# A change to a kernel

A Trainium2 kernel in raw Bass. Each change is traced through the code before it is run; then its result is given, and at the end why.

## The inputs

From the reference program:

~~~python
D_MODEL = 1024
BATCH = 1
SEQ = 256
DEPTH = 2
D_FF = 2816
FFN_RES_SCALE = 0.5
RMS_EPS = 1e-6
PLE_DIM = 256
QBLK = 128
A_HEADS = 8
A_KV_HEADS = 2
A_GROUP = A_HEADS // A_KV_HEADS
A_HEAD_DIM = 64
WINDOW = 128
B_HEADS = 8
B_Q_LORA = 256
B_KV_LORA = 128
B_NOPE_DIM = 64
B_ROPE_DIM = 32
B_V_DIM = 64
ROPE_THETA = 10000.0
C_HEADS = 16
C_HEAD_DIM = 64
FORGET_BIAS_CENTER = 3.0
N_EVEN = (DEPTH + 1) // 2
N_ODD = DEPTH // 2
EVEN_IN_SPLITS = (A_HEADS * A_HEAD_DIM, A_KV_HEADS * A_HEAD_DIM, A_KV_HEADS * A_HEAD_DIM, B_Q_LORA, B_KV_LORA, B_ROPE_DIM)
EVEN_IN_DIM = A_HEADS * A_HEAD_DIM + 2 * A_KV_HEADS * A_HEAD_DIM + B_Q_LORA + B_KV_LORA + B_ROPE_DIM
EVEN_MIX_DIM = A_HEADS * A_HEAD_DIM + B_HEADS * B_V_DIM
ODD_MIX_DIM = C_HEADS * C_HEAD_DIM
ODD_IN_DIM = 3 * ODD_MIX_DIM + C_HEADS
DEPTH_2 = 1
N_MEM = 256
EPS = 1e-6
NEG = -1e30
MOBA_HEADS = 8
MOBA_HD = 64
MOBA_WIDTH = MOBA_HEADS * MOBA_HD
MOBA_BLOCK = 256
MOBA_TOPK = 3
Q_CHUNK = 128
GMLP_GROUPS = 8
def setup_inputs(seed=0):
    out = dict(first_inputs(seed))
    for name, value in second_inputs(seed + 1).items():
        if name != "x":
            out[name + "_2"] = value
    return out
def setup_inputs(seed=0):
    import zlib
    import numpy as np
    out = dict(_drawn_inputs(seed))
    spreads = {}
    factors = {'ple_norm': 2.811,
     'ev_sinks': 3.7,
     'ev_cq_norm': 4.412,
     'ev_ckv_norm': 3.123,
     'norm_mix_g_2': 4.866,
     'gmlp_norm_g_2': 8.0,
     'norm_xa_g_2': 8.0,
     'norm_mem_g_2': 8.0,
     'norm_ffn_g_2': 30.88,
     'final_g_2': 31.968}
    for name, (base, spread) in spreads.items():
        noise = np.random.default_rng([zlib.crc32(name.encode()), seed]).standard_normal(out[name].shape)
        drawn = base * np.exp(spread * noise) if base else spread * noise
        out[name] = __import__('jax').numpy.asarray(drawn.astype(out[name].dtype))
    for name, factor in factors.items():
        out[name] = (out[name] * factor).astype(out[name].dtype)
    return out
~~~

## The kernel

This version passes the check below. Parts that the changes do not touch are left out, as marked.

~~~python
from contextlib import ExitStack
import concourse.bass as bass
from concourse import mybir
import numpy as np
F32 = mybir.dt.float32
F32R = mybir.dt.float32r
U32 = mybir.dt.uint32
BF16 = mybir.dt.bfloat16
ACT = mybir.ActivationFunctionType
ALU = mybir.AluOpType
AX = mybir.AxisListType.X
P = 128
T, D = 256, 1024
NT, KC = T // P, D // P
BLK, UB = 512, 4
# ... lines 16 to 32 left out
RING = 3
LEAD = 2
# ... lines 35 to 37 left out
def stream_plan():
    ffn = NFC * 3
    plan = []
    for l in range(DEPTH):
        plan.append((f"ffa{l}", ffn))
        if l == 0:
            plan += [("ev_in", 6), ("uq", 1), ("ukv", 1), ("ev_out", units(D, D))]
        else:
            plan += [("od_in", units(D, 3 * D)), ("od_out", units(D, D))]
        plan += [(f"ffb{l}", ffn), (f"ple_proj{l}", 1), (f"ple_gate{l}", units(D, D))]
    plan += [("in2", units(D, 4608)), ("moba", units(512, D)), ("gmlp", units(512, D)),
             ("xkv", units(D, D)), ("out2", units(D, D)), ("xq", units(D, 512)), ("xo", units(512, D)),
             ("peer_q", units(D, 2048)), ("peer", NKEYS // EC * 4)]
    return plan
N_UNITS = sum(n for _, n in stream_plan())
# ... lines 53 to 58 left out
GAINS, N_GAINS = columns(
    [(f"{n}{l}", KC) for l in range(DEPTH) for n in ("ffa", "mix", "ffb", "ple")]
# ... lines 61 to 90 left out
    def mark(self, *name):
        self.count += 1
        self.value[name] = self.count
        return self.sem, 1
# ... lines 95 to 105 left out
def build(nc, a, stop=None):
    with ExitStack() as ctx:
# ... lines 108 to 111 left out
        pe_done, act_done = Signal(sem("pe_done")), Signal(sem("act_done"))
        dve_done, pool_done = Signal(sem("dve_done")), Signal(sem("pool_done"))
        unit_loaded = [sem(f"unit_loaded{i}") for i in range(RING)]
# ... lines 115 to 124 left out
        raw = sb("raw", [RING, UB, BLK])
        w_hi, w_lo = sb("w_hi", [RING, UB, BLK], F32R), sb("w_lo", [RING, UB, BLK], F32R)
# ... lines 127 to 164 left out
        def f32(ap):
            return ap.bitcast(F32)
        ident = const("ident")
        last_gained = gated[:, 2:4, :].rearrange("p a b -> p (a b)")
        junk = gated[:, :, :].rearrange("p a b -> p (a b)")
        n_soon = CONSTS["trig_b"][0]
        first, at = {}, 0
        for name, n in stream_plan():
            first[name] = at
            at += n
        stored = list(range(N_UNITS))
        for l in range(DEPTH):
            p0 = first[f"ple_proj{l}"]
            stored[p0:p0 + 5] = [p0 + 4] + list(range(p0, p0 + 4))
        e0 = first["ev_in"]
        stored[e0:e0 + 6] = [e0 + 2, e0 + 3, e0 + 4, e0 + 5, e0, e0 + 1]
        g0, m0 = first["gmlp"], first["xkv"]
        stored[g0:g0 + 2], stored[m0:m0 + 2] = [m0, m0 + 1], [g0, g0 + 1]
        CROSSED = ("ffa1", "od_in", "in2")
        for n in CROSSED:
# ... lines 185 to 195 stand in the diff
        def split_hi(act, u):
            if u < N_UNITS and u not in plain:
                act.wait_ge(unit_loaded[u % RING], 16 * (u // RING + 1))
# ... lines 199 to 209 stand in the diff
            for b in range(UB):
                sp.dma_start(raw[:, u, b, :], unit[:, b, :]).then_inc(chunk_loaded[u][b], 16)
                if b == 0 and meanwhile:
                    meanwhile()
        def split_hi_chunk(act, u, b):
            act.wait_ge(chunk_loaded[u][b], 16)
            act.activation(w_hi[:, u, b, :], raw[:, u, b, :], ACT.Copy).then_inc(*act_done.mark("w_hi", u, b))
            if b == UB - 1:
                act_done.also("w_hi", u)
        def split_lo_chunk(dve, u, b):
            dve.wait_ge(*act_done["w_hi", u, b])
            dve.tensor_tensor(w_lo[:, u, b, :], raw[:, u, b, :], f32(w_hi[:, u, b, :]),
                              ALU.subtract).then_inc(*dve_done.mark("w_lo", u, b))
            if b == UB - 1:
# ... lines 224 to 230 stand in the diff
            pe.matmul(out, hi, w_lo[:, s, b, 0:width], start=False, stop=False)
            return pe.matmul(out, lo, w_hi[:, s, b, 0:width], start=False, stop=stop)
        def transpose_to(pe, out, src):
            return pe.transpose(out, src, ident[0:src.shape[0], 0:src.shape[0]])
        def wait_h(e, prev, half):
            if prev is None:
                e.wait_ge(x_loaded[half], 16)
            else:
                e.wait_ge(*dve_done["h", prev, half])
        def tensor_lift(pe, key, src, k0, chunks, b):
            for k in range(k0, min(k0 + 2, chunks)):
                for t in range(NT):
                    at = (k - k0) * T + t * P
                    last = transpose_to(pe, bank[b][:, at:at + P], src(t, k))
            last.then_inc(*pe_done.mark("lift", key, k0))
        def scalar_lift(act, key, k0, chunks, b, gain_of, hi):
            act.wait_ge(*pe_done["lift", key, k0])
            for k in range(k0, min(k0 + 2, chunks)):
                act.activation(hi[:, k, :], bank[b][:, (k - k0) * T:(k - k0 + 1) * T], ACT.Copy,
                               scale=gain_of(k) if gain_of else 1.0).then_inc(*act_done.mark("lift_hi", key, k))
            act_done.also("lift_hi", key, k0)
        def vector_lift(dve, key, k0, chunks, b, gain_of, hi, lo):
            dve.wait_ge(*act_done["lift_hi", key, k0])
            for k in range(k0, min(k0 + 2, chunks)):
                part = bank[b][:, (k - k0) * T:(k - k0 + 1) * T]
                if gain_of:
                    dve.scalar_tensor_tensor(lo[:, k, :], part, gain_of(k), f32(hi[:, k, :]), ALU.mult,
                                             ALU.subtract).then_inc(*dve_done.mark("lift_lo", key, k))
                else:
                    dve.tensor_tensor(lo[:, k, :], part, f32(hi[:, k, :]),
                                      ALU.subtract).then_inc(*dve_done.mark("lift_lo", key, k))
# ... lines 262 to 268 left out
        def tensor_first(pe):
            for k in range(UB):
# ... lines 271 to 274 left out
                last.then_inc(*pe_done.mark("lift", "ffa0", k))
        def scalar_first(act):
            for k in range(UB):
                act.wait_ge(*pe_done["lift", "ffa0", k])
                act.activation(x_hi[:, k, :], first_lift(k), ACT.Copy,
                               scale=gain("ffa0", k)).then_inc(*act_done.mark("lift_hi", "ffa0", k))
                split_hi_chunk(act, 0, k)
        def vector_first(dve):
            for k in range(UB):
                dve.wait_ge(*act_done["lift_hi", "ffa0", k])
                dve.scalar_tensor_tensor(x_lo[:, k, :], first_lift(k), gain("ffa0", k), f32(x_hi[:, k, :]), ALU.mult,
                                         ALU.subtract).then_inc(*dve_done.mark("lift_lo", "ffa0", k))
                split_lo_chunk(dve, 0, k)
        def scalar_first_rest(act):
            wait_h(act, None, 1)
            scalar_squares(act, "ffa0", h_tile, D, 0)
            for k in (4, 6):
                scalar_lift(act, "ffa0", k, KC, k // 2, lambda k: gain("ffa0", k), x_hi)
# ... lines 293 to 295 left out
            act.wait_ge(*pool_done["rstd", "ffa0"])
        def vector_first_rest(dve):
            vector_mean(dve, "ffa0", D, 0)
            for k in (4, 6):
                vector_lift(dve, "ffa0", k, KC, k // 2, lambda k: gain("ffa0", k), x_hi, x_lo)
# ... lines 301 to 303 left out
            dve.wait_ge(*pool_done["rstd", "ffa0"])
        def wait_first(pe, k):
            if k < UB or k % 2 == 0:
                pe.wait_ge(*act_done["lift_hi", "ffa0", k])
                pe.wait_ge(*dve_done["lift_lo", "ffa0", k])
            pe.wait_ge(*act_done["w_hi", k // UB, k % UB])
            pe.wait_ge(*dve_done["w_lo", k // UB, k % UB])
# ... lines 311 to 320 left out
        def pool_root(pool, key, col):
            pool.wait_ge(*dve_done["mean", key])
            pool.tensor_tensor(small[:, col + 4:col + 6], small[:, col + 2:col + 4], const("power"),
                               ALU.pow).then_inc(*pool_done.mark("rstd", key))
# ... lines 325 to 328 left out
        def scalar_normed(act, key, part, name, prev, banks=(6, 7, 2, 3)):
            for i in (0, 1):
                scalar_lift(act, key, 4 * part + 2 * i, KC, banks[2 * part + i], lambda k: gain(name, k), x_hi)
            if part:
                wait_h(act, prev, 1)
                scalar_squares(act, key, h_tile, D, 0)
                act.wait_ge(*pool_done["rstd", key])
        def vector_normed(dve, key, part, name, banks=(6, 7, 2, 3)):
            for i in (0, 1):
                vector_lift(dve, key, 4 * part + 2 * i, KC, banks[2 * part + i], lambda k: gain(name, k), x_hi, x_lo)
            if part:
                vector_mean(dve, key, D, 0)
                dve.wait_ge(*pool_done["rstd", key])
        def crossed(i):
            return {1: 2, 2: 1}.get(i, i)
        def x_at(first=0):
            return (lambda k: x_hi[:, first + k, :]), (lambda k: x_lo[:, first + k, :])
        def a_at(first=0):
# ... lines 347 to 350 left out
        def tensor_plain_unit(pe, u, operand, ks, pair, width, base, name):
            pe.wait_ge(unit_loaded[u % RING], 16 * (u // RING + 1))
            for t in range(NT):
                for k in ks:
                    last = pe.matmul(bank[pair[t]][:, 0:width], operand(k)[:, t * P:(t + 1) * P],
                                     raw[:, u % RING, base + k - ks[0], 0:width], start=k == ks[0], stop=k == ks[-1])
                last.then_inc(*pe_done.mark("block", *name, t))
            pe_done.also("used", u)
        def tensor_unit(pe, u, operand, chunks, ks, pair, width, base=0, ready=None, between=None, name=None):
            hi, lo = operand
            s = u % RING
# ... lines 362 to 373 left out
        def tensor_to_h(pe, stage, u0, operand, chunks, ready, hand, begun=False):
            for n in range(2):
                pair = ((6, 7) if begun else (4, 5), (0, 1))[n]
                for i, k0 in enumerate(range(0, chunks, UB)):
                    u = u0 + (n * chunks + k0) // UB
# ... lines 379 to 386 left out
        def tensor_begun_rest(pe, stage, u, att, t, c):
# ... lines 388 to 390 left out
            last = product(pe, bank[6 + t][:, :], u % RING, c, BLK, x_hi[:, 4 + c, t * P:(t + 1) * P],
# ... lines 392 to 396 left out
        def tensor_begin(pe, u, att, i):
# ... lines 398 to 401 left out
            last = product(pe, bank[6 + t][:, :], u % RING, k, BLK, a_hi[:, k, t * P:(t + 1) * P], a_lo[:, k, t * P:(t + 1) * P],
# ... lines 403 to 407 left out
        def scalar_to_h(act, u0, chunks, hand, ahead=0):
            last = u0 + 2 * chunks // UB - 1
            for u in range(u0 + ahead, last):
# ... lines 411 to 420 left out
        def ffn_up(n, c):
            return first[n] + (2 * c if c < 2 else 3 * c - 2)
# ... lines 423 to 441 left out
        def tensor_down_half(pe, key, c, half):
            s = ffn_down(key, c) % RING
# ... lines 444 to 462 left out
        def tensor_ffn(pe, n, prev, hand):
            def ready(k):
                (wait_first(pe, k) if n == "ffa0" else wait_lift(pe, n, k))
# ... lines 466 to 476 left out
            for c in range(2, NFC):
                def free(t, c=c):
                    pe.wait_ge(*dve_done["mid", n, 0 if c == 2 else c - 1, t])
                tensor_up_half(pe, n, c, 0, ffn_up(n, c), free=free)
                tensor_back(pe, n, c - 1)
                tensor_up_half(pe, n, c, 1, ffn_up(n, c) + 1)
# ... lines 483 to 496 left out
        def scalar_ffn(act, n, prev, hand):
# ... lines 498 to 507 left out
            if n != "ffa0":
                split_hi(act, ffn_up(n, 0) + LEAD)
# ... lines 510 to 515 left out
            for c in range(1, NFC):
                split_hi(act, ffn_up(n, c) + LEAD)
                if n in CROSSED and c == 1:
                    silu(0)
                split_hi(act, ffn_up(n, c) + 1 + LEAD)
# ... lines 521 to 528 left out
        def vector_ffn(dve, n, prev, hand):
# ... lines 530 to 537 left out
            def lo(c):
# ... lines 539 to 541 left out
                dve.tensor_tensor(to, bank[TR[b]][:, :], f32(a_hi[:, 2 * b:2 * b + 2, :].rearrange("p f t -> p (f t)")),
                                  ALU.subtract).then_inc(*dve_done.mark("a_lo", n, c))
            if n != "ffa0":
                split_lo(dve, ffn_up(n, 0) + LEAD)
# ... lines 546 to 551 left out
            for c in range(1, NFC):
                split_lo(dve, ffn_up(n, c) + LEAD)
                if n in CROSSED and c == 1:
                    both(0)
                split_lo(dve, ffn_up(n, c) + 1 + LEAD)
# ... lines 557 to 575 left out
        def tensor_ple(pe, l, prev, hand):
            key, g0, p0 = f"ple{l}", first[f"ple_gate{l}"], first[f"ple_proj{l}"]
# ... lines 578 to 592 left out
        def scalar_ple_start(act, l, prev):
# ... lines 594 to 596 left out
            scalar_normed(act, f"ple{l}", 0, f"ple{l}", prev, PLE_BANKS)
        def scalar_ple(act, l, prev, hand):
            key, g0, p0 = f"ple{l}", first[f"ple_gate{l}"], first[f"ple_proj{l}"]
# ... lines 600 to 613 left out
        def vector_ple_start(dve, l):
            dve.wait_ge(*act_done["ple_a_hi", l])
            dve.tensor_tensor(a_lo[:, 2:4, :], ple_in, f32(a_hi[:, 2:4, :]),
                              ALU.subtract).then_inc(*dve_done.mark("ple_a_lo", l))
            vector_normed(dve, f"ple{l}", 0, f"ple{l}", PLE_BANKS)
        def vector_ple(dve, l, hand):
            key, g0, p0 = f"ple{l}", first[f"ple_gate{l}"], first[f"ple_proj{l}"]
            def adds(n):
                for t in range(NT):
                    cols = slice(n * BLK, (n + 1) * BLK)
                    dve.wait_ge(*act_done["ple_gate", l, n, t])
                    dve.wait_ge(*pe_done["block", key, "proj", n, t])
                    dve.tensor_tensor(ple_gate[:, t, cols], bank[PROJ_BANKS[n][t]][:, :], ple_gate[:, t, cols],
                                      ALU.mult).then_inc(*dve_done.mark("ple_gated", l, n, t))
                    dve.wait_ge(*dve_done["ple_gated", l, n, t])
                    dve.tensor_tensor(h[:, t, cols], h[:, t, cols], ple_gate[:, t, cols],
                                      ALU.add).then_inc(*dve_done.mark("h", key, n, t))
                dve_done.also("h", key, n)
            split_lo(dve, p0 + LEAD)
            vector_normed(dve, key, 1, key, PLE_BANKS)
            split_lo(dve, g0 + LEAD)
            split_lo(dve, g0 + 1 + LEAD)
            adds(0)
            split_lo(dve, g0 + 2 + LEAD)
            hand()
            adds(1)
            split_lo(dve, g0 + 3 + LEAD)
# ... lines 641 to 647 stand in the diff
            for j in range(i, i + m):
                for t in range(NT):
                    at = (j - i) * T + t * P
                    last = transpose_to(pe, bank[b][0:rows, at:at + P], src(t, j))
            last.then_inc(*pe_done.mark("turn", key, i))
        def turned_out(e, by, key, i, places, b, scale):
            e.wait_ge(*pe_done["turn", key, i])
            for r0, r1, c0, c1, place in places:
                if by == 0:
                    last = e.activation(place, bank[b][r0:r1, c0:c1], ACT.Copy, scale=scale)
                else:
                    last = e.tensor_scalar(place, bank[b][r0:r1, c0:c1], scale, None, ALU.mult)
            last.then_inc(*(act_done, dve_done)[by].mark("turned", key, i))
        def whole(dst, i, m, rows=P):
            return [(0, rows, 0, m * T, dst[0:rows, i:i + m, :].rearrange("p a b -> p (a b)"))]
        def halves(dst, i, m, top, bottom):
            out = []
            for j in range(m):
                out.append((0, 64, j * T, (j + 1) * T, dst[0:64, top(i + j), :]))
                out.append((64, P, j * T, (j + 1) * T, dst[64:P, bottom(i + j), :]))
# ... lines 668 to 679 left out
        class Attention:
# ... lines 681 to 776 left out
            def vector_step(self, dve, s):
# ... lines 778 to 809 left out
                if self.at(s) and sink is not None:
                    dve.wait_ge(*dve_done["low", key, s])
                    dve.tensor_tensor(self.col(3, s), self.col(1, s), sink[:, h0:h0 + 2],
                                      ALU.subtract).then_inc(*dve_done.mark("gap", key, s))
# ... lines 814 to 822 left out
            def vector_out(self, dve, r):
                dve.wait_ge(*act_done["o_hi", self.key, r])
                for hi, lo, psum in self.outs(r):
                    last = dve.tensor_tensor(lo, psum, f32(hi), ALU.subtract)
# ... lines 827 to 840 left out
        def rotate(dve, key, x1, x2, cos, sin, t1, t2):
# ... lines 842 to 848 left out
            dve.tensor_tensor(x1, x1, t2, ALU.subtract).then_inc(*dve_done.mark("rot5", key))
# ... lines 850 to 880 left out
        def tensor_even(pe, prev, hand):
            e0, uq, ukv, o0 = first["ev_in"], first["uq"], first["ukv"], first["ev_out"]
            for at, n in enumerate((1, 2, 0)):
                pair, width = PIN_BANKS[n], (BLK, BLK, 256)[n]
                for i in range(2):
                    u = e0 + 2 * at + i
# ... lines 887 to 914 left out
            for s in range(N_CHAIN):
# ... lines 916 to 920 left out
                if s > N_CHAIN - 6 and s < N_CHAIN - 1:
                    tensor_begun_rest(pe, "mix0", o0 + 1, "B", 0, s - N_CHAIN + 5)
# ... lines 923 to 936 left out
                if BEGIN <= s < BEGIN + 8:
# ... lines 938 to 940 left out
                    tensor_begin(pe, o0, "A", s - BEGIN)
            for c in range(UB):
                tensor_begun_rest(pe, "mix0", o0 + 1, "B", 1, c)
            tensor_to_h(pe, "mix0", o0, mixed_at(), KC, None, hand, begun=True)
# ... lines 945 to 968 left out
        def scalar_even(act, prev, hand):
            e0, o0 = first["ev_in"], first["ev_out"]
            split_hi(act, e0 + LEAD)
            scalar_normed(act, "mix0", 1, "mix0", prev)
            act.wait_ge(*pool_done["cleared", "even"])
            split_hi(act, e0 + 1 + LEAD)
            out_pin(act, 1, 0)
            split_hi(act, e0 + 2 + LEAD)
# ... lines 977 to 979 left out
            split_hi(act, e0 + 3 + LEAD)
# ... lines 981 to 989 left out
            split_hi(act, o0)
            act.wait_ge(*pool_done["rstd", "ckv"])
# ... lines 992 to 996 left out
            for s in range(N_CHAIN):
# ... lines 998 to 1002 left out
                if s == BEGIN:
                    split_hi(act, o0 + 1)
                if s == N_CHAIN - 4:
                    split_hi(act, o0 + LEAD)
            scalar_to_h(act, o0, KC, hand, ahead=1)
        def vector_even(dve, hand):
            e0, o0 = first["ev_in"], first["ev_out"]
            dve.wait_ge(sinks_loaded, 16)
            dve.tensor_scalar(sinks, sinks, -1.0, None, ALU.mult).then_inc(*dve_done.mark("sinks"))
            split_lo(dve, e0 + LEAD)
            vector_normed(dve, "mix0", 1, "mix0")
            dve.wait_ge(*pool_done["cleared", "even"])
            split_lo(dve, e0 + 1 + LEAD)
            out_pin(dve, 1, 1)
            split_lo(dve, e0 + 2 + LEAD)
            vector_mean(dve, "cq", QLORA, 8)
            split_lo(dve, e0 + 3 + LEAD)
# ... lines 1020 to 1032 left out
            dve.wait_ge(*pool_done["rstd", "ckv"])
            out_q(dve, 1, 0)
            turned_out(dve, 1, "qa", 2, turn_qa(2), 3, DA ** -0.5)
            split_lo(dve, o0)
# ... lines 1037 to 1045 left out
            for s in range(N_CHAIN):
# ... lines 1047 to 1051 left out
                if s == BEGIN + 1:
                    split_lo(dve, o0 + 1)
                if s == N_CHAIN - 3:
                    split_lo(dve, o0 + LEAD)
            vector_project_to_h(dve, "mix0", o0, KC, hand, begun=True, ahead=1)
        def pool_even(pool):
            pool.wait_ge(*dve_done["mid", "ffa0", 3, 1])
# ... lines 1059 to 1062 left out
            pool.memset(v_b, 0.0).then_inc(*pool_done.mark("cleared", "even"))
# ... lines 1064 to 1092 left out
        def tensor_odd(pe, prev, hand):
            o0 = first["od_in"]
            def unit(i):
                n, k0, u = i // 2, 4 * (i % 2), o0 + crossed(i)
# ... lines 1097 to 1130 left out
            for s in range(N_CHAIN):
# ... lines 1132 to 1134 left out
                if s > N_CHAIN - 6 and s < N_CHAIN - 1:
                    tensor_begun_rest(pe, "mix1", first["od_out"] + 1, "C1", 0, s - N_CHAIN + 5)
# ... lines 1137 to 1148 left out
                if BEGIN + 1 <= s < BEGIN + 9:
# ... lines 1150 to 1152 left out
                    tensor_begin(pe, first["od_out"], "C0", s - BEGIN - 1)
            for c in range(UB):
                tensor_begun_rest(pe, "mix1", first["od_out"] + 1, "C1", 1, c)
            tensor_to_h(pe, "mix1", first["od_out"], mixed_at(), KC, None, hand, begun=True)
# ... lines 1157 to 1165 left out
        def scalar_odd(act, prev, hand):
            o0 = first["od_in"]
            act.wait_ge(wf_loaded, 16)
            act.activation(f_hi[:, :, :], f_raw, ACT.Copy).then_inc(*act_done.mark("f_hi"))
            split_hi(act, o0 + LEAD)
            scalar_normed(act, "mix1", 1, "mix1", prev, MIX1_BANKS)
            act.wait_ge(*pool_done["cleared", "odd"])
            split_hi(act, o0 + 1 + LEAD)
            split_hi(act, o0 + 2 + LEAD)
# ... lines 1175 to 1179 left out
            split_hi(act, o0 + 3 + LEAD)
            out_c(act, 0, 1)
            split_hi(act, o0 + 4 + LEAD)
            split_hi(act, o0 + 5 + LEAD)
# ... lines 1184 to 1187 left out
            for s in range(N_CHAIN):
                att_c[0].scalar_step(act, s)
                att_c[1].scalar_step(act, s - 8)
                if s < 6:
                    split_hi(act, o0 + 6 + s + LEAD)
# ... lines 1193 to 1197 left out
                if s == N_CHAIN - 4:
                    split_hi(act, first["od_out"] + LEAD)
            scalar_to_h(act, first["od_out"], KC, hand, ahead=1)
        def vector_odd(dve, hand):
            o0 = first["od_in"]
            dve.wait_ge(*act_done["f_hi"])
            dve.tensor_tensor(f_lo[:, :, :], f_raw, f32(f_hi[:, :, :]), ALU.subtract).then_inc(*dve_done.mark("f_lo"))
            split_lo(dve, o0 + LEAD)
            vector_normed(dve, "mix1", 1, "mix1", MIX1_BANKS)
            dve.wait_ge(*pool_done["cleared", "odd"])
            split_lo(dve, o0 + 1 + LEAD)
            split_lo(dve, o0 + 2 + LEAD)
# ... lines 1210 to 1225 left out
            dve.tensor_tensor(lf, z, lf, ALU.subtract).then_inc(*dve_done.mark("forget", "logf"))
            split_lo(dve, o0 + 3 + LEAD)
# ... lines 1228 to 1232 left out
            split_lo(dve, o0 + 4 + LEAD)
            split_lo(dve, o0 + 5 + LEAD)
# ... lines 1235 to 1238 left out
            for s in range(N_CHAIN):
                att_c[1].vector_step(dve, s - 8)
                att_c[0].vector_step(dve, s)
                if s < 6:
                    split_lo(dve, o0 + 6 + s + LEAD)
# ... lines 1244 to 1248 left out
                if s == N_CHAIN - 3:
                    split_lo(dve, first["od_out"] + LEAD)
            vector_project_to_h(dve, "mix1", first["od_out"], KC, hand, begun=True, ahead=1)
        def vector_project_to_h(dve, stage, u0, chunks, hand, begun=False, ahead=0):
            per = chunks // UB
            for i in range(ahead, per):
                split_lo(dve, u0 + i + LEAD)
            vector_to_h(dve, stage, 0, begun)
            for i in range(per - 1):
                split_lo(dve, u0 + per + i + LEAD)
            hand()
            vector_to_h(dve, stage, 1)
            split_lo(dve, u0 + 2 * per - 1 + LEAD)
        def pool_odd(pool):
# ... lines 1263 to 1267 left out
            pool.memset(k_in[:, :, :, DC + 1:], 1.0).then_inc(*pool_done.mark("cleared", "odd"))
# ... lines 1269 to 1314 left out
        def tensor_moba(pe, prev, hand):
            m0, mo, gm, kv, o2 = (first[n] for n in ("in2", "moba", "gmlp", "xkv", "out2"))
# ... lines 1317 to 1339 left out
            def out_part(n, t):
                for c in range(UB):
                    pe.wait_ge(*dve_done["o_lo", "M", UB * t + c])
                    last = product(pe, bank[MB_BANKS[n][t]][:, :], (mo + n) % RING, c, BLK, a_hi[:, c, t * P:(t + 1) * P],
# ... lines 1344 to 1420 left out
        def scalar_moba(act, prev, hand):
            m0, mo, gm, kv, o2 = (first[n] for n in ("in2", "moba", "gmlp", "xkv", "out2"))
# ... lines 1423 to 1436 left out
            act.wait_ge(*pool_done["cleared", "moba"])
# ... lines 1438 to 1467 left out
            act.wait_ge(*pool_done["rstd", "mem"])
# ... lines 1469 to 1486 left out
        def vector_moba(dve, hand):
            m0, mo, gm, kv, o2 = (first[n] for n in ("in2", "moba", "gmlp", "xkv", "out2"))
# ... lines 1489 to 1492 left out
            dve.wait_ge(*pool_done["rstd", "final1"])
# ... lines 1494 to 1499 left out
            dve.wait_ge(*pool_done["rstd", "mix2"])
# ... lines 1501 to 1512 left out
            dve.wait_ge(*pool_done["cleared", "moba"])
# ... lines 1514 to 1528 left out
            dve.wait_ge(*pool_done["rstd", "v"])
# ... lines 1530 to 1562 left out
            dve.wait_ge(*pool_done["rstd", "mem"])
            out_mem(dve, 1, 0)
            for n in range(2):
                split_lo(dve, kv + n + LEAD)
                weigh("mb", D, n)
            split_lo(dve, kv + 2 + LEAD)
            for i in (0, 1):
                vector_lift(dve, "gates", 2 * i, KC, (6, 7)[i], None, x_hi, x_lo)
            split_lo(dve, kv + 3 + LEAD)
            out_mem(dve, 1, 1)
            split_lo(dve, o2 + LEAD)
            for i in (2, 3):
                vector_lift(dve, "gates", 2 * i, KC, (2, 3)[i - 2], None, x_hi, x_lo)
            split_lo(dve, o2 + 1 + LEAD)
            vector_to_h(dve, "out2", 0)
            split_lo(dve, o2 + 2 + LEAD)
            hand()
            vector_to_h(dve, "out2", 1)
            split_lo(dve, o2 + 3 + LEAD)
        def pool_moba(pool):
            pool.wait_ge(*dve_done["o_lo", "C1", 7])
            pool.dma_start(wm, a["gmlp_w"]).then_inc(gmlp_w_loaded, 16)
            pool.dma_start(g_row, a["gmlp_g"].partition_broadcast(P)).then_inc(gmlp_g_loaded, 16)
# ... lines 1586 to 1597 stand in the diff
        XA_BANKS = (2, 3, 6, 7)
        def tensor_cross_start(pe, prev):
            tensor_normed(pe, "xa", prev, 0, XA_BANKS)
            for i in (0, 2):
                tensor_turn(pe, "kx", lambda t, x: kn[:, t, x * P:(x + 1) * P], P, i, 2, 6 + i // 2)
        def turn_queries(pe, t):
            pe.wait_ge(*(act_done, dve_done)[t]["xq"])
            for x in range(HEADS_X):
                last = transpose_to(pe, bank[6 + t][:, x * P:(x + 1) * P], qn_x[:, t, x * P:(x + 1) * P])
            last.then_inc(*pe_done.mark("turn", "qx", t))
        def queries_turned(t):
            return qt_x[:, :, t * P:(t + 1) * P], bank[6 + t][:, :].rearrange("p (h q) -> p h q", q=P)
        def tensor_cross(pe, prev, hand):
            q0, xo = first["xq"], first["xo"]
            def queries(i, t, ks):
                for k in ks:
                    if t == 0:
                        wait_lift(pe, "xa", k)
                    last = product(pe, bank[4 + t][:, :], (q0 + i) % RING, k - 4 * i, BLK, x_hi[:, k, t * P:(t + 1) * P],
                                   x_lo[:, k, t * P:(t + 1) * P], k == 0, k == KC - 1)
                return last
            def out_part(t, ks):
                for k in ks:
                    last = product(pe, bank[6 + t][:, :], xo % RING, k, BLK, a_hi[:, k, t * P:(t + 1) * P],
                                   a_lo[:, k, t * P:(t + 1) * P], k == 0, k == UB - 1)
                return last
            take(pe, q0)
# ... lines 1625 to 1629 left out
            take(pe, q0 + 1)
            queries(1, 0, range(4, 8)).then_inc(*pe_done.mark("block", "xq", 0, 0))
            queries(0, 1, range(2, 4)).then_inc(*pe_done.mark("used", q0))
# ... lines 1633 to 1637 left out
            queries(1, 1, range(6, 8)).then_inc(*pe_done.mark("block", "xq", 0, 1))
            pe_done.also("used", q0 + 1)
# ... lines 1640 to 1648 left out
            take(pe, xo)
# ... lines 1650 to 1660 left out
            pe_done.also("used", xo)
            tensor_to_h(pe, "cross", xo, a_at(), UB, None, hand, begun=True)
# ... lines 1663 to 1665 left out
        def scalar_cross(act, prev, hand):
            q0 = first["xq"]
            scalar_normed(act, "xa", 1, "xa", prev, XA_BANKS)
            split_hi(act, q0 + LEAD)
            act.activation(small[:, 80:81], gains[:, 0:1], ACT.Exp, scale=0.0)
            act.wait_ge(*pe_done["block", "xq", 0, 0])
            scale_out(act, 0, bank[4][:, :], qn_x[:, 0, :]).then_inc(*act_done.mark("xq"))
            split_hi(act, q0 + 1 + LEAD)
# ... lines 1674 to 1688 left out
            scalar_to_h(act, first["xo"], 4, hand)
# ... lines 1690 to 1692 left out
        def vector_cross(dve, hand):
            q0, xo = first["xq"], first["xo"]
            vector_normed(dve, "xa", 1, "xa", XA_BANKS)
            split_lo(dve, q0 + LEAD)
# ... lines 1697 to 1702 left out
            dve.wait_ge(*pe_done["block", "xq", 0, 1])
            scale_out(dve, 1, bank[5][:, :], qn_x[:, 1, :]).then_inc(*dve_done.mark("xq"))
# ... lines 1705 to 1711 left out
            split_lo(dve, q0 + 1 + LEAD)
            att_x.vector_out(dve, 2)
            att_x.vector_out(dve, 3)
            split_lo(dve, xo + LEAD)
# ... lines 1716 to 1718 left out
            split_lo(dve, xo + 1 + LEAD)
        N_BLK, PER = 4, 4
        n_pairs, n_lists = NT * HEADS_P, NT * HEADS_P * 2
        N_CHUNKS, N_OCT = NKEYS // EC, T // OCT
        Q_UNITS, UPS = 2 * N_BLK, 2 * (N_BLK + N_CHUNKS)
        N_SLOTS = UPS + 2 * N_CHUNKS
# ... lines 1725 to 1754 left out
        q0 = first["peer_q"]
# ... lines 1756 to 1826 left out
        def vector_ranks(dve):
            dve.wait_ge(*dve_done["found", ("pairs", N_BLK - 1), True])
            dve.tensor_tensor(buf["expv"], value, value[:, :, 0:1].broadcast_to([P, n_pairs, TOPK]),
                              ALU.subtract).then_inc(*dve_done.mark("routed", "less"))
# ... lines 1831 to 1873 left out
        def vector_thirds(dve):
            dve.wait_ge(*act_done["routed", "weight"])
            dve.tensor_tensor(rest, bank[0][:, 0:T], routed[:, 2, :], ALU.subtract).then_inc(*dve_done.mark("rest", 1))
# ... lines 1877 to 1879 left out
            dve.tensor_tensor(routed[:, 4, :], rest, routed[:, 3, :], ALU.subtract).then_inc(*dve_done.mark("rest", 3))
# ... lines 1881 to 1928 left out
        def park_table(sp, o):
            sp.wait_ge(*act_done["table", o])
            sp.dma_start(parked_t[:, :, o * OCT:(o + 1) * OCT, :].rearrange("q p t j -> p q (t j)"),
                         oct_table[:, o % N_STAGES, :, :, :].rearrange("p q t j -> p q (t j)")).then_inc(
                table_parked[o % N_STAGES], 16)
        def load_table(sp, piece):
            if piece < N_TABLES:
                for i in range(N_STAGES):
                    sp.wait_ge(table_parked[i], 16 * len(range(i, N_OCT, N_STAGES)))
            else:
                sp.wait_ge(*dve_done["weighed", (piece - N_TABLES + 1) * (PIECE // EC) - 1, 1])
            sp.dma_start(tables[:, piece % N_TABLES, :, :].rearrange("p t j -> p (t j)"),
# ... lines 1941 to 1943 left out
        def down_slot(c):
            return UPS + 2 * c
# ... lines 1946 to 1958 left out
        def park_chunk(sp, c):
            sp.wait_ge(*act_done["evacuated", N_BLK + c, 1])
            sp.dma_start(parked_a[c], stages[c % N_STAGES]).then_inc(chunk_parked[c % N_STAGES], 16)
        def read_chunk(sp, c):
            sp.wait_ge(chunk_parked[c % N_STAGES], 16 * (c // N_STAGES + 1))
            if c >= N_READS:
                sp.wait_ge(*pe_done["back", "peer", c - N_READS, 1])
            sp.dma_start(read[:, c % N_READS, :, :], parked_a[c]).then_inc(chunk_read[c % N_READS], 16)
# ... lines 1967 to 1998 left out
        def vector_second(dve, c):
            for b in range(2):
                dve.wait_ge(*act_done["second_hi_part", c, b])
                dve.tensor_tensor(second_lo[c % 3][:, 2 * b:2 * b + 2, :], gated[:, 2 * b:2 * b + 2, :],
                                  f32(second_hi[c % 3][:, 2 * b:2 * b + 2, :]),
                                  ALU.subtract).then_inc(*dve_done.mark("second_lo", c))
        def tensor_last(pe):
            c, u = N_CHUNKS - 1, q0 + down_slot(N_CHUNKS - 1)
# ... lines 2007 to 2010 left out
            for t in range(NT):
                for half in range(2):
                    for f in range(EC):
                        last = product(pe, bank[2 * t + half][:, :], (u + f // 2) % RING, 2 * (f % 2) + half, BLK,
# ... lines 2015 to 2017 left out
        def tensor_second(pe, c, i):
            u = q0 + down_slot(c) + i
# ... lines 2020 to 2033 left out
        def tensor_peer(pe, prev):
            for s in range(N_SLOTS):
                if s >= UPS - 2 and s % 2 == 0 and s < UPS - 2 + 2 * N_CHUNKS:
                    tensor_chunk_back(pe, (s - UPS + 2) // 2)
# ... lines 2038 to 2040 left out
                if s >= UPS:
                    tensor_second(pe, (s - UPS) // 2, s % 2)
                    continue
                n, k0 = s // 2, UB * (s % 2)
                take(pe, q0 + s)
                if n >= 2 and not k0:
                    pe.wait_ge(*act_done["evacuated", n - 2, 1])
                tensor_unit(pe, q0 + s, x_at(), KC, range(k0, k0 + UB), PAIRS_P[n % 2], BLK,
# ... lines 2049 to 2059 left out
        def scalar_peer(act, prev):
            for s in range(N_SLOTS):
                split_hi(act, q0 + s + LEAD)
                if s == 0:
                    scalar_normed(act, "ffn", 1, "ffn", prev)
                if s % 2 == 0 and 2 <= s <= UPS:
# ... lines 2066 to 2084 left out
                if s >= UPS - 2 and s % 2 == 0 and s < UPS - 2 + 2 * N_CHUNKS:
                    scalar_second(act, (s - UPS + 2) // 2)
        def vector_peer(dve):
            for s in range(N_SLOTS):
# ... lines 2089 to 2101 left out
                if s in (30, 33):
                    vector_match(dve, s // 33)
                if s == 31:
                    vector_weights(dve)
                if s in (31, 34):
                    vector_pick(dve, s // 34)
                if s in (32, 35):
                    vector_gather(dve, s // 35, ("row_i", "col_i")[s // 35])
                if s == 36:
                    vector_thirds(dve)
                for o in octs_of(s):
                    vector_hot(dve, o)
                late = s >= UPS - 2 and s % 2 == 0 and s < UPS - 2 + 2 * N_CHUNKS
                if late:
                    vector_weigh(dve, (s - UPS + 2) // 2)
                split_lo(dve, q0 + s + LEAD)
                if s == 0:
                    vector_normed(dve, "ffn", 1, "ffn")
                if late:
                    vector_second(dve, (s - UPS + 2) // 2)
# ... lines 2122 to 2131 stand in the diff
                    load_unit(sp, q0 + s + LEAD + RING)
                if s % 2 == 0 and 2 * N_BLK + 2 <= s <= UPS:
                    park_chunk(sp, s // 2 - 1 - N_BLK)
                for o in octs_of(s - 2):
                    park_table(sp, o)
                if s >= UPS - 8 and s % 8 == 0 and (s - UPS + 8) // 8 < N_PIECES:
                    load_table(sp, (s - UPS + 8) // 8)
                if s >= UPS - 7 and s % 2 == 1 and (s - UPS + 7) // 2 < N_CHUNKS:
                    read_chunk(sp, (s - UPS + 7) // 2)
        final_row = one_i[:, 0:D]
        def out_cols(half):
            return slice(half * BLK, (half + 1) * BLK)
        def scalar_out(act):
            for t in range(NT):
                for half in range(2):
                    act.wait_ge(*dve_done["h", "peer", half, t])
                    if t or half:
                        act.wait_ge(*act_done["last_square"])
                    act.activation(junk[:, 0:BLK], h[:, t, out_cols(half)], ACT.Square,
                                   accum_out=small[:, 24 + 2 * t + half:25 + 2 * t + half]).then_inc(*act_done.mark("last_square"))
                    act_done.also("last_square", t, half)
            act.wait_ge(*pool_done["last_rstd", 1])
# ... lines 2154 to 2156 left out
        def vector_out(dve):
            for t in range(NT):
# ... lines 2159 to 2175 left out
                dve.wait_ge(*pool_done["last_rstd", t])
# ... lines 2177 to 2180 left out
        def pool_out(pool):
            for t in range(NT):
                pool.wait_ge(*dve_done["last_mean", t])
                pool.tensor_tensor(small[:, 32 + t:33 + t], small[:, 30 + t:31 + t], const("power")[:, t:t + 1],
                                   ALU.pow).then_inc(*pool_done.mark("last_rstd", t))
        def sync_out(sp):
            for t, c0, c1, made in ((0, 0, D, dve_done["out", 0, 1]), (1, 0, BLK, act_done["out", 1, 0]),
                                    (1, BLK, D, dve_done["out", 1, 1])):
                sp.wait_ge(*made)
                sp.dma_start(a["out"][t * P:(t + 1) * P, c0:c1], h[:, t, c0:c1]).then_inc(out_stored, 16)
            sp.wait_ge(out_stored, 48)
        def tensor_program(pe):
# ... lines 2193 to 2198 left out
            tensor_ffn(pe, "ffa0", None, lambda: tensor_normed(pe, "mix0", "ffa0", 0))
            pe.wait_ge(more_consts_loaded, 16)
            tensor_even(pe, "ffa0", lambda: tensor_normed(pe, "ffb0", "mix0", 0))
            tensor_ffn(pe, "ffb0", "mix0", lambda: tensor_normed(pe, "ple0", "ffb0", 0, PLE_BANKS))
            tensor_ple(pe, 0, "ffb0", lambda: tensor_normed(pe, "ffa1", "ple0", 0))
            tensor_ffn(pe, "ffa1", "ple0", lambda: tensor_normed(pe, "mix1", "ffa1", 0, MIX1_BANKS))
            tensor_odd(pe, "ffa1", lambda: tensor_normed(pe, "ffb1", "mix1", 0))
            tensor_ffn(pe, "ffb1", "mix1", lambda: tensor_normed(pe, "ple1", "ffb1", 0, PLE_BANKS))
            tensor_ple(pe, 1, "ffb1", lambda: tensor_moba_lift(pe, "ple1", 0))
            tensor_moba(pe, "ple1", lambda: tensor_cross_start(pe, "out2"))
            tensor_cross(pe, "out2", lambda: tensor_normed(pe, "ffn", "cross", 0))
            tensor_peer(pe, "cross")
        def scalar_program(act):
# ... lines 2212 to 2214 left out
            scalar_ffn(act, "ffa0", None, lambda: scalar_normed(act, "mix0", 0, "mix0", "ffa0"))
            scalar_even(act, "ffa0", lambda: scalar_normed(act, "ffb0", 0, "ffb0", "mix0"))
            scalar_ffn(act, "ffb0", "mix0", lambda: scalar_ple_start(act, 0, "ffb0"))
            scalar_ple(act, 0, "ffb0", lambda: scalar_normed(act, "ffa1", 0, "ffa1", "ple0"))
            scalar_ffn(act, "ffa1", "ple0", lambda: scalar_normed(act, "mix1", 0, "mix1", "ffa1", MIX1_BANKS))
            scalar_odd(act, "ffa1", lambda: scalar_normed(act, "ffb1", 0, "ffb1", "mix1"))
            scalar_ffn(act, "ffb1", "mix1", lambda: scalar_ple_start(act, 1, "ffb1"))
            scalar_ple(act, 1, "ffb1", lambda: scalar_moba_lift(act, 0))
            scalar_moba(act, "ple1", lambda: scalar_cross_start(act, "out2"))
            scalar_cross(act, "out2", lambda: scalar_normed(act, "ffn", 0, "ffn", "cross"))
            scalar_peer(act, "cross")
            scalar_out(act)
        def vector_program(dve):
            dve.wait_ge(gains_loaded, 16)
            vector_first(dve)
            vector_ffn(dve, "ffa0", None, lambda: vector_normed(dve, "mix0", 0, "mix0"))
            dve.wait_ge(more_consts_loaded, 16)
            vector_even(dve, lambda: vector_normed(dve, "ffb0", 0, "ffb0"))
            vector_ffn(dve, "ffb0", "mix0", lambda: vector_ple_start(dve, 0))
            vector_ple(dve, 0, lambda: vector_normed(dve, "ffa1", 0, "ffa1"))
            vector_ffn(dve, "ffa1", "ple0", lambda: vector_normed(dve, "mix1", 0, "mix1", MIX1_BANKS))
            vector_odd(dve, lambda: vector_normed(dve, "ffb1", 0, "ffb1"))
            vector_ffn(dve, "ffb1", "mix1", lambda: vector_ple_start(dve, 1))
            vector_ple(dve, 1, lambda: vector_moba_lift(dve, 0))
            vector_moba(dve, lambda: vector_cross_start(dve))
            vector_cross(dve, lambda: vector_normed(dve, "ffn", 0, "ffn"))
# ... lines 2241 to 2261 stand in the diff
            sp.dma_start(consts[:, 0:n_soon], a["consts"][:, 0:n_soon]).then_inc(consts_loaded, 16)
            sp.dma_start(gains[:, :], a["gains"]).then_inc(gains_loaded, 16)
            def load_x(c0, c1, loaded):
                sp.dma_start(h[:, :, c0:c1], a["x"][:, c0:c1].rearrange("(t p) d -> p t d", p=P)).then_inc(loaded, 16)
            load_x(0, T, x_begun)
            load_by_chunks(sp, 0, lambda: load_x(T, BLK, x_loaded[0]))
            load_x(BLK, D, x_loaded[1])
            load_by_chunks(sp, 1)
            for u in range(2, q0 + LEAD + RING):
                load_unit(sp, u)
                if u == 9:
                    sp.dma_start(consts[:, n_soon:], a["consts"][:, n_soon:]).then_inc(more_consts_loaded, 16)
            sync_peer(sp)
            sync_out(sp)
        for program in (tensor_program, scalar_program, vector_program, pool_program, sync_program):
            program(Rehearsal())
        for signal in (pe_done, act_done, dve_done, pool_done):
            signal.count, signal.counted = 0, True
        block = ctx.enter_context(nc.Block())
# ... lines 2281 to 2307 left out
def lay_out(x):
# ... lines 2309 to 2333 left out
    for l in range(DEPTH):
        for n in ("ffa", "mix", "ffb", "ple"):
# ... lines 2336 to 2356 left out
~~~

## The check

Each version is built for the chip and then run in the instruction-level simulator with its race detector on. The run must end, and the outputs must be finite and agree with the reference within bounds. A version can fail by a data race, a semaphore race, a deadlock, NaN or inf, wrong values, a read of memory that it has not written, or a refusal by the build. The simulator fills memory that was never written with NaN and refuses most reads of bytes that still belong to an earlier tile.

## Change 1, to the kernel above

~~~diff
--- before.py
+++ after.py
@@ -185,11 +185,15 @@
             u = first[n]
             stored[u + 1], stored[u + 2] = u + 2, u + 1
         plain = (first["uq"], first["ukv"])
+        own = {u0 + i for u0, n in ((first["ffa1"] + LEAD, 4), (first["in2"] + LEAD, 5)) for i in range(n)}
+        lent = set(range(8, N_UNITS)) - set(plain) - own
+        def remainder_made(u):
+            return (pool_done if u in lent else dve_done)["w_lo", u]
         def load_unit(sp, u):
             if u - RING in plain:
                 sp.wait_ge(*pe_done["used", u - RING])
             elif u >= RING:
-                sp.wait_ge(*dve_done["w_lo", u - RING])
+                sp.wait_ge(*remainder_made(u - RING))
             size = P * UB * BLK
             sp.dma_start(raw[:, u % RING, :, :].rearrange("p b n -> p (b n)"),
                          a["w"][stored[u] * size:(stored[u] + 1) * size].rearrange("(p n) -> p n", p=P)).then_inc(unit_loaded[u % RING], 16)
@@ -199,11 +203,17 @@
                 if u >= RING:
                     act.wait_ge(*pe_done["used", u - RING])
                 act.activation(w_hi[:, u % RING, :, :], raw[:, u % RING, :, :], ACT.Copy).then_inc(*act_done.mark("w_hi", u))
-        def split_lo(e, u):
-            if u < N_UNITS and u not in plain:
-                e.wait_ge(*act_done["w_hi", u])
-                e.tensor_tensor(w_lo[:, u % RING, :, :], raw[:, u % RING, :, :], f32(w_hi[:, u % RING, :, :]),
-                                ALU.subtract).then_inc(*dve_done.mark("w_lo", u))
+        def split_lo(dve, u):
+            if u < N_UNITS and u not in plain and u not in lent:
+                dve.wait_ge(*act_done["w_hi", u])
+                dve.tensor_tensor(w_lo[:, u % RING, :, :], raw[:, u % RING, :, :], f32(w_hi[:, u % RING, :, :]),
+                                  ALU.subtract).then_inc(*dve_done.mark("w_lo", u))
+        def remainders(pool, u0, u1):
+            for u in range(u0, u1):
+                if u in lent:
+                    pool.wait_ge(*act_done["w_hi", u])
+                    pool.tensor_tensor(w_lo[:, u % RING, :, :], raw[:, u % RING, :, :], f32(w_hi[:, u % RING, :, :]),
+                                       ALU.subtract).then_inc(*pool_done.mark("w_lo", u))
         def load_by_chunks(sp, u, meanwhile=None):
             size = P * UB * BLK
             unit = a["w"][stored[u] * size:(stored[u] + 1) * size].rearrange("(p b n) -> p b n", p=P, b=UB)
@@ -224,7 +234,7 @@
                 dve_done.also("w_lo", u)
         def take(pe, u):
             pe.wait_ge(*act_done["w_hi", u])
-            pe.wait_ge(*dve_done["w_lo", u])
+            pe.wait_ge(*remainder_made(u))
             return u % RING
         def product(pe, out, s, b, width, hi, lo, start, stop):
             pe.matmul(out, hi, w_hi[:, s, b, 0:width], start=start, stop=False)
@@ -641,7 +651,6 @@
         def pool_ple(pool, l):
             pool.wait_ge(*dve_done["o_lo", ("B", "C1")[l], 7])
             pool.dma_start(ple_in, a[f"p{l}"]).then_inc(p_loaded, 16)
-            pool_root(pool, f"ple{l}", 0)
         def tensor_turn(pe, key, src, rows, i, m, b, free=()):
             for signal, name in free:
                 pe.wait_ge(*signal[name])
@@ -1586,12 +1595,16 @@
             pool.dma_start(between_row, a["final_norm"].partition_broadcast(P)).then_inc(between_loaded, 16)
             pool.memset(qt_m, 0.0)
             pool.memset(values_m, 0.0).then_inc(*pool_done.mark("cleared", "moba"))
+            remainders(pool, first["ple_gate1"] + LEAD, first["in2"] + LEAD)
             pool_root(pool, "final1", 40)
             pool_root(pool, "mix2", 0)
+            remainders(pool, first["in2"] + LEAD, first["moba"] + LEAD)
             pool.wait_ge(*dve_done["o_lo", "M", 7])
             pool.dma_start(memory, a["mem"].rearrange("(t p) d -> p t d", p=P)).then_inc(mem_loaded, 16)
             pool_root(pool, "v", 24)
+            remainders(pool, first["moba"] + LEAD, first["gmlp"] + LEAD)
             pool_root(pool, "mem", 32)
+            remainders(pool, first["gmlp"] + LEAD, first["xq"] + LEAD)
         kt_x, qn_x, qt_x = view(2048, HEADS_X, T), view(4096, NT, 512), view(5120, HEADS_X, T)
         att_x = Attention("X", HEADS_X, lambda n: [0, 1], lambda hd, n: qt_x[:, hd, n * P:(n + 1) * P], lambda hd: kt_x[:, hd, :],
                           lambda hd, t: vn[:, t, hd * DX:(hd + 1) * DX], a_at(), None, view(7168, 3, BLK), wide=True)
@@ -2122,10 +2135,13 @@
         def pool_peer(pool):
             pool.wait_ge(*dve_done["o_lo", "X", 3])
             pool.dma_start(keys, a["subkeys"]).then_inc(keys_loaded, 16)
+            remainders(pool, first["xo"] + LEAD, q0 + LEAD + 1)
             pool_root(pool, "ffn", 0)
+            remainders(pool, q0 + LEAD + 1, q0 + UPS + LEAD + 6)
             for i in (1, 2):
                 pool.wait_ge(chunk_parked[i], 16 * len(range(i, N_CHUNKS, N_STAGES)))
             pool.dma_start(final_row, a["final_g"].partition_broadcast(P)).then_inc(final_g_loaded, 16)
+            remainders(pool, q0 + UPS + LEAD + 6, N_UNITS)
         def sync_peer(sp):
             for s in range(N_SLOTS):
                 if q0 + s + LEAD + RING < N_UNITS:
@@ -2241,21 +2257,38 @@
             vector_peer(dve)
             vector_out(dve)
         def pool_program(pool):
+            e0, o0, d0 = first["ev_in"], first["ev_out"], first["od_in"]
             pool.wait_ge(consts_loaded, 16)
             pool_root(pool, "ffa0", 0)
+            remainders(pool, LEAD, ffn_up("ffa0", 4) + LEAD)
             pool_even(pool)
+            remainders(pool, ffn_up("ffa0", 4) + LEAD, e0 + LEAD + 1)
             pool_root(pool, "mix0", 0)
+            remainders(pool, e0 + LEAD + 1, e0 + LEAD + 3)
             pool_root(pool, "cq", 8)
+            remainders(pool, e0 + LEAD + 3, o0)
             pool_root(pool, "ckv", 16)
+            remainders(pool, o0, o0 + LEAD + 1)
+            pool_ple(pool, 0)
+            remainders(pool, o0 + LEAD + 1, first["ffb0"] + LEAD + 1)
             pool_root(pool, "ffb0", 0)
-            pool_ple(pool, 0)
+            remainders(pool, first["ffb0"] + LEAD + 1, first["ple_proj0"] + LEAD + 1)
+            pool_root(pool, "ple0", 0)
+            remainders(pool, first["ple_proj0"] + LEAD + 1, first["ffa1"] + LEAD + 1)
             pool_root(pool, "ffa1", 0)
             pool_odd(pool)
+            remainders(pool, first["ffa1"] + LEAD + 1, d0 + LEAD + 1)
             pool_root(pool, "mix1", 0)
+            remainders(pool, d0 + LEAD + 1, first["od_out"] + LEAD + 1)
+            pool_ple(pool, 1)
+            remainders(pool, first["od_out"] + LEAD + 1, first["ffb1"] + LEAD + 1)
             pool_root(pool, "ffb1", 0)
-            pool_ple(pool, 1)
+            remainders(pool, first["ffb1"] + LEAD + 1, first["ple_proj1"] + LEAD + 1)
+            pool_root(pool, "ple1", 0)
+            remainders(pool, first["ple_proj1"] + LEAD + 1, first["ple_gate1"] + LEAD)
             pool_moba(pool)
             pool_root(pool, "xa", 0)
+            remainders(pool, first["xq"] + LEAD, first["xo"] + LEAD)
             pool_peer(pool)
             pool_out(pool)
         def sync_program(sp):
~~~

### Trace

1. Hunks in order.
 - `own`, `lent` and `remainder_made` are new. `load_unit` waits on the maker of unit `u - RING`.
 - `split_lo` skips lent units. `remainders` makes them on GpSimd into `w_lo` and increments `pool_done`.
 - `take` waits through `remainder_made`.
 - `pool_ple` loses `pool_root`.
 - `pool_moba` and `pool_peer` gain `remainders` calls.
 - `pool_program` interleaves `remainders` with the roots. `pool_ple` moves ahead of the `ffb` root, and the `ple` roots become separate calls.

2. Numbering. NFC is not printed; D_FF 2816 in 256 columns suggests 11, so an ffn takes 33 units, and `units(D, D)` is taken as 4.
 - ffa0 0, ev_in 33, uq 39, ukv 40, ev_out 41, ffb0 45, ple_proj0 78, ple_gate0 79.
 - ffa1 83, od_in 116, od_out 128, ffb1 132, ple_proj1 165, ple_gate1 166.
 - in2 170, moba 188, gmlp 190, xkv 192, out2 196, xq 200, xo 202, peer_q 204.
 - `own` is 85–88 and 172–176.

3. Is each lent unit made exactly once? The `remainders` bounds run 2, 12, 36, 38, 41, 44, 48, 81, 86, 119, 131, 135, 168, 168, 172, 190, 192, 202, 204, 207, then `q0 + UPS + 8`, then N_UNITS. They are contiguous, with one empty range at 168. Units 2–7 and `own` stay with `split_lo`. No unit is missed or doubled, so every name that `take` looks up is marked.

4. Legality. The new instruction is an elementwise subtract over SBUF operands; no PSUM operand reaches GpSimd. Four-byte operands are aligned. `w_lo` was already an F32R output of the same subtract on the Vector engine. Nothing in the Trainium skill bars this dtype on GpSimd. The shared port pair named on its SBUF page costs time only: one engine blocks until the other finishes.

5. Slot reuse in `w_lo`. Unit 30 is in slot 0. GpSimd waits `act_done["w_hi", 30]`; that ACT instruction came after `act.wait_ge(*pe_done["used", u - RING])`, so the PE has finished with unit 27. At a change of maker, unit 87 (Vector) follows 84 (GpSimd) in slot 0: `w_hi` 87 waits for used 84, and the PE used 84 only after `take` saw the `pool_done` value. For `raw`, `load_unit` waits on the remainder of `u - 3`, which itself followed the ACT read. Slot 0 after plain unit 39 is covered by `used` 39, behind the PE's earlier use of 36. The chain holds in all three buffers.

6. GpSimd does not order consecutive instructions across its cores. Can a `pool_done` wait pass early? Each root and subtract carries its own completion increment, and completion needs all eight cores. Consecutive remainders write different ring slots and read what ACT and DMA produced, so neither reads the other's output.

7. Does an in-order GpSimd queue block a root that ACT needs before splitting the queued unit?
 - mix0: units to 35 precede the root. `scalar_even` runs `split_hi(act, e0 + LEAD)`, unit 35, before `scalar_normed`, which waits on the root.
 - cq: 36 and 37 precede it; ACT splits both before line 977. Unit 38 comes after the root.
 - ckv: 38 only. The next unit, 41, follows the root, while ACT splits it before waiting on `rstd ckv`.
 - 42 and 43 are split at `BEGIN` and `N_CHAIN - 4`. Unit 43 needs only `used` 40.

8. `pool_ple(0)` now sits after 43 and waits `o_lo B 7`. Could that need 44? The PE reaches `tensor_to_h` after the chain, and unit 44 is `o0 + 3`, so attention output does not depend on it. The earlier DMA into `ple_in` is now guarded by `dve_done["o_lo", ("B", "C1")[l], 7]` rather than also by the ffb mean. The view's placement is left out. The printed line ties the overwrite to the last attention output.

9. The ffn and ple roots: ffb0 takes units to 47 first, matching `split_hi(act, ffn_up(n, 0) + LEAD)`; ple0 takes to 80, matching `split_lo(dve, p0 + LEAD)` before `vector_normed` part 1. The positions of ACT's normed calls in these two functions are left out.

10. ffa1: GpSimd makes 83 and 84, runs the root, then `pool_odd`. DVE makes 55–58, which covers up-projections c = 0..2, so a wait inside `pool_odd` on those would be met. Its opening lines are omitted. In even, `mid ffa0 3` needs units to 8, and 8–11 are made before `pool_even`. For odd, units to 118 then precede mix1, and ACT splits 118 before `scalar_normed`. Units 119–130 precede `o_lo C1 7`, and 130 needs only `used` 127.

11. moba: the memsets follow one printed wait, then 168–171. The last of these is split at the end of `ple`, before the roots final1 and mix2. DVE covers 172–176. Units 177–189 precede the `o_lo M 7` wait and root v; ACT's order there is omitted, but 188–189 are the output weights of that attention. Units 190 and 191 precede root mem, and by the `stored` swap they hold the xkv data the mem result needs. Units 192–201 follow.

12. xa: `scalar_cross` normalizes before splitting 202, and GpSimd runs root xa before 202. ffn: 204–206 come first, matching `split_hi(act, q0 + s + LEAD)` at s = 0 before the normed call.

13. Last part. GpSimd goes to `q0 + UPS + 7`, then waits for all parked chunks. The sync engine parks the last chunk at s = UPS, after loading `q0 + UPS + 5`, which waits on the remainder of `q0 + UPS + 2`, already made. Unit `q0 + UPS + 7` loads at s = UPS + 2, behind that park. The wait is met without `q0 + UPS + 8`.

14. Removed waits: for lent units DVE no longer waits on `w_hi`, and the PE no longer waits on DVE through `take`. Did another buffer lean on these? The printed neighbours carry their own: `free` on `mid`, `wait_h` on `h`, `wait_lift`, `second_hi_part`, `turn` with `free`. The omitted bodies leave a remainder of doubt about a PSUM bank freed only by the old wait.

15. Weighing: no printed line yields a cycle, race or missing name. The riskiest access is GpSimd's write to `w_lo`, closed by the `w_hi` wait that itself follows `used`. The open risks are a hidden bank hand-over (a data race) and the wait in `pool_odd` (a deadlock). The forecast is a pass.

Verdict before the run: it passes the check (chance of passing: 70 in 100).

### Result

The version passed the check.

## Why change 1 passed

A near version deadlocked:

~~~text
DeadlockException: Deadlock detected!
simulate(): machine quiescent with 9 timeline(s) still parked — deadlock:
  Core 0: PL waits for SP, SP waits for PL.
  Core 0: PL is stuck at I-17402 (EventSemaphore, just before kernel.py:2143): chunk_parked1 (Sem132) is 160 and must be >= 176. SP I-18246 (DMACopy, kernel.py:1974) would add 16, but comes 1 instruction after I-18244, where SP is stuck.
  Core 0: SP is stuck at I-18244 (DMACopy, kernel.py:198): pool_done (Sem103) is 278 and must be >= 279. PL I-17405 (TensorTensor, kernel.py:215) would add 1, but comes 2 instructions after I-17402, where PL is stuck; 63 more instructions would add to it.
[cut]
~~~

From that version to this one:

~~~diff
--- before.py
+++ after.py
@@ -2138,9 +2138,9 @@
             remainders(pool, first["xo"] + LEAD, q0 + LEAD + 1)
             pool_root(pool, "ffn", 0)
-            remainders(pool, q0 + LEAD + 1, q0 + UPS + LEAD)
+            remainders(pool, q0 + LEAD + 1, q0 + UPS + LEAD + 6)
             for i in (1, 2):
                 pool.wait_ge(chunk_parked[i], 16 * len(range(i, N_CHUNKS, N_STAGES)))
             pool.dma_start(final_row, a["final_g"].partition_broadcast(P)).then_inc(final_g_loaded, 16)
-            remainders(pool, q0 + UPS + LEAD, N_UNITS)
+            remainders(pool, q0 + UPS + LEAD + 6, N_UNITS)
         def sync_peer(sp):
             for s in range(N_SLOTS):
~~~

The riskiest place is the end of `pool_peer`. GpSimd waits there for parked chunks, while the sync queue parks chunks only between loads that wait for GpSimd's own remainders.

At `s = UPS` the sync engine runs `load_unit(sp, q0 + s + LEAD + RING)`, unit `q0 + UPS + 5`. It waits on `remainder_made(u - RING)`, the remainder of `q0 + UPS + 2`. Only then comes `park_chunk(sp, s // 2 - 1 - N_BLK)`, the last chunk.

In the near version the call before those waits stopped at `q0 + UPS + LEAD`, exclusive, so `q0 + UPS + 2` was queued behind the `chunk_parked` waits. The message shows this cycle. PL needs `chunk_parked1` at 176 and has 160. The SP copy that adds 16 lies behind I-18244, which needs `pool_done` 279, and I-17405, which adds it, lies behind I-17402.

The passing line `remainders(pool, q0 + LEAD + 1, q0 + UPS + LEAD + 6)` makes units through `q0 + UPS + 7` first. The load at `s = UPS` and the park after it can then proceed. The rule comes from the code and the message: a queue must not wait for something that another queue issues only after a later instruction of the first. The pass does not settle chip behaviour; that is not run.

The trace in hindsight. The forecast was right. Step 13 decided it: it names the load of `q0 + UPS + 5`, its wait on the remainder of `q0 + UPS + 2`, and the park behind it, which is the near version's cycle.

Some details are false. Step 6 says "Consecutive remainders write different ring slots"; GpSimd makes 41 next after 38, and 177 next after 171, and each pair shares a slot. Roots lie between them, and the later `w_hi` wait follows `used` of the earlier unit, so no harm follows. Step 10 says "DVE makes 55–58, which covers up-projections c = 0..2"; DVE makes 85–88, `ffn_up` starts c = 0 at 83, and GpSimd makes 83 and 84. Step 13 says "waits for all parked chunks"; the loop is `for i in (1, 2)`, so only those two semaphores are waited on.

Steps 7 to 11 and 14 rested partly on left-out lines. The pass settles in the simulator the doubts about `pool_odd` and a bank hand-over.

To carry over. When work that frees a ring slot moves to another engine's in-order queue, check each wait already on that queue: whatever meets it must not be issued behind a load that needs work still queued after that wait.
